# A change to a kernel

A Trainium2 kernel in raw Bass. Each change is traced through the code before it is run; then its result is given, and at the end why.

## The inputs

From the reference program:

~~~python
D_MODEL = 1024
BATCH = 1
SEQ = 256
DEPTH = 2
ATTN_HEAD_DIM = 64
ATTN_HEADS = D_MODEL // (2 * ATTN_HEAD_DIM)
ATTN_WIDTH = ATTN_HEADS * 2 * ATTN_HEAD_DIM
Q_BLOCK = 128
NUM_BUCKETS = 32
MAX_EXACT = NUM_BUCKETS // 2
MAX_DISTANCE = 128
SSD_D_INNER = 2 * D_MODEL
SSD_HEAD_DIM = 64
SSD_HEADS = SSD_D_INNER // SSD_HEAD_DIM
SSD_GROUPS = 4
SSD_D_STATE = 128
SSD_CONV = 4
SSD_CHUNK = 128
SSD_CONV_DIM = SSD_D_INNER + 2 * SSD_GROUPS * SSD_D_STATE
SSD_IN_DIM = 2 * SSD_D_INNER + 2 * SSD_GROUPS * SSD_D_STATE + SSD_HEADS
FFN_DIM = D_MODEL * 7 // 2
N_EXPERTS = 8
TOP_K = 2
NORM_EPS = 1e-6
kernel_name = "hybrid_diffattn_ssd_moe"
_drawn_inputs = setup_inputs
def setup_inputs(seed: int = 0) -> dict:
    key = jax.random.key(seed)
    ks = iter(jax.random.split(key, 40))
    n_even = (DEPTH + 1) // 2
    n_odd = DEPTH // 2
    def nrm(shape, scale):
        return jax.random.normal(next(ks), shape, jnp.float32) * scale
    def gain(shape):
        return 1.0 + nrm(shape, 0.02)
    dt0 = jnp.exp(jax.random.uniform(next(ks), (n_odd, SSD_HEADS), jnp.float32)
                  * (math.log(0.1) - math.log(0.001)) + math.log(0.001))
    dt_bias = dt0 + jnp.log(-jnp.expm1(-dt0))
    a_log = jnp.log(jax.random.uniform(next(ks), (n_odd, SSD_HEADS), jnp.float32, minval=1.0, maxval=16.0))
    return {
        "x": nrm((BATCH, SEQ, D_MODEL), 1.0),
        "rel_bias": nrm((NUM_BUCKETS, ATTN_HEADS), 0.5),
        "norm_mix": gain((DEPTH, D_MODEL)),
        "norm_ffn": gain((DEPTH, D_MODEL)),
        "attn_w_in": nrm((n_even, D_MODEL, 3 * ATTN_WIDTH), D_MODEL ** -0.5),
        "attn_q_gain": gain((n_even, ATTN_HEAD_DIM)),
        "attn_k_gain": gain((n_even, ATTN_HEAD_DIM)),
        "attn_lambda": nrm((n_even, 4, ATTN_HEAD_DIM), 0.1),
        "attn_subln": gain((n_even, 2 * ATTN_HEAD_DIM)),
        "attn_w_out": nrm((n_even, ATTN_WIDTH, D_MODEL), ATTN_WIDTH ** -0.5),
        "ffn_w_gate": nrm((n_even, D_MODEL, FFN_DIM), D_MODEL ** -0.5),
        "ffn_w_up": nrm((n_even, D_MODEL, FFN_DIM), D_MODEL ** -0.5),
        "ffn_w_down": nrm((n_even, FFN_DIM, D_MODEL), FFN_DIM ** -0.5),
        "ssd_w_in": nrm((n_odd, D_MODEL, SSD_IN_DIM), D_MODEL ** -0.5),
        "ssd_conv_w": nrm((n_odd, SSD_CONV, SSD_CONV_DIM), SSD_CONV ** -0.5),
        "ssd_conv_b": nrm((n_odd, SSD_CONV_DIM), 0.02),
        "ssd_dt_bias": dt_bias,
        "ssd_a_log": a_log,
        "ssd_d": gain((n_odd, SSD_HEADS)),
        "ssd_norm": gain((n_odd, SSD_D_INNER)),
        "ssd_w_out": nrm((n_odd, SSD_D_INNER, D_MODEL), SSD_D_INNER ** -0.5),
        "moe_router": nrm((n_odd, D_MODEL, N_EXPERTS), D_MODEL ** -0.5),
        "moe_w_gate": nrm((n_odd, N_EXPERTS, D_MODEL, FFN_DIM), D_MODEL ** -0.5),
        "moe_w_up": nrm((n_odd, N_EXPERTS, D_MODEL, FFN_DIM), D_MODEL ** -0.5),
        "moe_w_down": nrm((n_odd, N_EXPERTS, FFN_DIM, D_MODEL), FFN_DIM ** -0.5),
    }
def setup_inputs(seed=0):
    import zlib
    import numpy as np
    out = dict(_drawn_inputs(seed))
    spreads = {}
    factors = {}
    for name, (base, spread) in spreads.items():
        noise = np.random.default_rng([zlib.crc32(name.encode()), seed]).standard_normal(out[name].shape)
        drawn = base * np.exp(spread * noise) if base else spread * noise
        out[name] = __import__('jax').numpy.asarray(drawn.astype(out[name].dtype))
    for name, factor in factors.items():
        out[name] = (out[name] * factor).astype(out[name].dtype)
    return out
~~~

## The kernel

This version passes the check below. Parts that the changes do not touch are left out, as marked.

~~~python
import math
from contextlib import ExitStack
import numpy as np
import concourse.bass as bass
from concourse import mybir
F32 = mybir.dt.float32
F32R = mybir.dt.float32r
I32 = mybir.dt.int32
ALU = mybir.AluOpType
ACT = mybir.ActivationFunctionType
AX_X = mybir.AxisListType.X
P = 128
D = 1024
KD = D // P
T = 256
TT = T // P
HEADS = 8
HD = 64
# ... lines 19 to 21 left out
GROUPS = 4
NSTATE = 128
SH = 32
HPG = SH // GROUPS
E = 8
SLOTS = 96
# ... lines 28 to 36 left out
QUARTER = 1024
SLOT = 4096
# ... lines 39 to 45 stand in the diff
NCONST = _at
NORM_MIX, NORM_FFN, CONV_B, SSD_NORM, SUBLN, Q_GAIN, K_GAIN = 0, 16, 32, 56, 72, 73, 74
ROWS_B = 75
NDIST = 2 * P + P - 1
def constants():
    c = np.zeros((P, NCONST), np.float32)
    i = np.arange(P)
    def put(name, v):
        a, b = CONSTS[name]
        c[:, a:b] = v
    put("ident", np.eye(P))
    put("anti", np.eye(P)[::-1])
    put("mean_d", 1.0 / D)
    put("mean_hd", (i[:, None] // HD == i[None, :] // HD) / HD)
# ... lines 60 to 65 stand in the diff
    put("rank_of", (E - np.arange(E))[None, :])
    put("eps", EPS)
# ... lines 68 to 84 left out
class Chain:
    def __init__(self, eng, sem):
        self.eng, self.sem, self.n = eng, sem, 0
    def link(self, ins):
        self.n += 1
        ins.then_inc(self.sem, 1)
        self.eng.wait_ge(self.sem, self.n)
class Banks:
# ... lines 93 to 95 left out
        self.at = {}
    def plan(self, name, bank, tile=None):
        self.at[name] = (bank, self.count[bank], self.fulls[bank], tile)
        self.count[bank] += 1
        self.fulls[bank] += tile is None
    def claim(self, pe, name):
        b, k = self.at[name][:2]
        if k:
            pe.wait_ge(self.free[b], k)
    def finish(self, ins, name):
        assert self.at[name][3] is None
        ins.then_inc(self.full[self.at[name][0]], 1)
    def ready(self, eng, name):
        b, _, k, tile = self.at[name]
        if tile:
            self.tile_end(eng, tile)
        else:
            eng.wait_ge(self.full[b], k + 1)
    def release(self, ins, name):
        ins.then_inc(self.free[self.at[name][0]], 1)
    def released(self, eng, name):
        b, k = self.at[name][:2]
        eng.wait_ge(self.free[b], k + 1)
# ... lines 119 to 154 left out
def hybrid_trunk(nc, x, rel_bias, norm_mix, norm_ffn, attn_w_in, attn_q_gain, attn_k_gain, attn_lambda,
# ... lines 156 to 165 left out
    with ExitStack() as ctx:
        def sb(name, shape, dt=F32):
            return ctx.enter_context(nc.sbuf_tensor(name, shape, dt))
        def sem(name):
            return ctx.enter_context(nc.semaphore(name))
        cst = sb("cst", [P, NCONST])
# ... lines 172 to 175 left out
        small = sb("small", [P, 64])
# ... lines 177 to 182 left out
        def act_parts(at, *shape):
            names = " ".join("abcd"[:len(shape)])
# ... lines 185 to 190 stand in the diff
        ehidT_full = act_parts(4096, 2, 2, 4, P)
        hTg, ehidT = hTg_full[:, :, :, 0:SLOTS], ehidT_full[:, :, :, :, 0:SLOTS]
        HEAD = KD * T
        SLOT_AT = 3 * HEAD
# ... lines 195 to 201 left out
        def carve(spec, region, at, end):
            got = []
            for shape in spec:
                n = int(np.prod(shape))
                v = region[:, at:at + n]
                if len(shape) > 1:
                    names = " ".join("abc"[:len(shape)])
                    v = v.rearrange(f"p ({names}) -> p {names}", **{"abc"[i]: s for i, s in enumerate(shape)})
                got.append(v)
                at += n
            assert at <= end, (at, end)
            return got
        LAYER = (mem, HEAD, SLOT_AT + 3 * SLOT)
        qT, kT, V, oT, bias, A, L, lam_in, st, sqb, rq = carve(
            [(HEADS, T), (HEADS, T), (TT, D), (HEADS, T), (HEADS, T), (2, 384), (2, 2 * 384), (4 * HD,), (2, 16),
# ... lines 217 to 225 stand in the diff
        AT = slot_mem(3)[:, 0:HEADS * 384].rearrange("p (h n) -> p h n", h=HEADS)
        onehot, ubias = tables[0:BUCKETS + 1, 0:NDIST], tables[0:HEADS, 384:384 + NDIST]
# ... lines 228 to 254 left out
        def C(name, n=P):
            a, b = CONSTS[name]
            return cst[0:n, a:b]
        bank = [ctx.enter_context(nc.psum_tensor(f"bank{b}", [P, 512], F32)) for b in range(8)]
# ... lines 259 to 261 left out
        w_used = sem("w_used")
        def dense_tile_end(eng, tile):
            eng.wait_ge(w_used, 4 * DENSE[tile] + 4)
        B = Banks(full, free, dense_tile_end)
        DENSE_NORM = {("attn_out", 1): 1, ("ffn_down", NC_F - 1): 2}
        CONV_TILES = [("ssd_b", 0), ("ssd_c", 0)] + [("ssd_x", t) for t in range(4)]
        CORE_AT = {("ssd_x", 3): 0, ("ssd_z", 0): 1, ("ssd_z", 1): 2, ("ssd_z", 2): 3}
# ... lines 269 to 273 left out
        for at in range(28):
# ... lines 275 to 299 left out
        for b in range(4):
            B.plan(("ffn_acc", b), b, ("ffn_down", NC_F - 1) if b == 3 else None)
# ... lines 302 to 321 stand in the diff
        XNAT_BANK = {0: 5, 2: 6, 1: 7, 3: 0}
        B.plan("logits", 4)
# ... lines 324 to 375 left out
        h_ready = sem("h_ready")
        qk_sq, qk_rstd = sem("qk_sq"), sem("qk_rstd")
# ... lines 378 to 389 stand in the diff
        list_ready, this_ready = sem("list_ready"), sem("this_ready")
# ... lines 391 to 427 left out
        def _(sp):
            sp.dma_start(xin[:, :, :], x[0].rearrange("(a p) n -> p a n", p=P)).then_inc(in_x, 16)
            for q in range(4):
                sp.dma_start(quarter(view("attn_q", DENSE_SLOT[0]), q), quarter(SOURCE["attn_q"](0), q))\
                    .then_inc(in_first[q], 16)
                if q == 1:
                    sp.dma_start(cst[:, P:NCONST], const[:, P:NCONST]).then_inc(in_const, 16)
            for src, part, r0, c0 in (
# ... lines 436 to 443 left out
                sp.dma_start(rows[r0:r0 + n, part, c0:c0 + wd], src).then_inc(in_rows, 16)
            sp.dma_start(small[0:SH, 16:17], ssd_d[0].rearrange("(n a) -> n a", a=1)).then_inc(in_misc, 16)
            sp.dma_start(relb[0:BUCKETS, :], rel_bias).then_inc(in_misc, 16)
            sp.dma_start(onehot[:, :], hot).then_inc(in_misc, 16)
            sp.dma_start(lam_in, attn_lambda.rearrange("o a d -> o (a d)").broadcast_to([P, 4 * HD])).then_inc(in_lam, 16)
# ... lines 449 to 455 left out
            def job_tiles(e, job, first):
                for m, (kind, c) in enumerate(ET):
# ... lines 458 to 462 left out
                    elif slot < 3:
                        sp.wait_ge(y_ready, GROUPS)
# ... lines 465 to 477 left out
        def _(pool):
# ... lines 479 to 486 left out
            pool.dma_start(alog[:, 0, :], ssd_a_log[0:1, :].broadcast_to([P, SH])).then_inc(in_dt, 16)
            pool.dma_start(alog[:, 1, :], ssd_dt_bias[0:1, :].broadcast_to([P, SH])).then_inc(in_dt, 16)
# ... lines 489 to 497 left out
            for c in range(NC_F):
                for hf in range(2):
                    pool.wait_ge(gate_silu_done, 2 * c + hf + 1)
# ... lines 501 to 521 stand in the diff
            pool.wait_ge(token_rate, 1)
            pool.dma_start(gain_row, norm_ffn[1:2, :].broadcast_to([P, D])).then_inc(in_gain_row, 16)
# ... lines 524 to 557 left out
        def _(pe):
            def mm(o, lhsT, rhs, start, stop, shared=False):
                return nc.tensor.matmul(o, lhsT, rhs, start=start, stop=stop, skip_group_check=shared)
# ... lines 561 to 570 left out
            ones = sqT.rearrange("p k t -> p (k t)")
# ... lines 572 to 576 left out
            B.finish(nc.tensor.transpose(bank[2][:, 0:16], rows[0:16, 1, :], cst[0:16, 0:16]), "mix")
# ... lines 578 to 598 left out
            def project(tile, banks, q, fresh=None):
                if fresh and q == 0:
                    keep_busy(banks[0], 2)
                if fresh == 0 and q == 0:
                    keep_busy(banks[0], 3, 512, xin[:, 0, :])
                if fresh is not None:
                    pe.wait_ge(h_lo, 4 * fresh + q + 1)
                for j in range(2):
                    w = parts(tile, q, j)
                    k = 2 * q + j
                    for m in range(4):
                        last = three(bank[banks[m // 2]][:, (m % 2) * T:(m % 2 + 1) * T],
                                     [p[:, m * P:(m + 1) * P] for p in w], [h2[:, part, k, :] for part in range(2)],
                                     k == 0 and m % 2 == 0, k == KD - 1 and m % 2 == 1)
                last.then_inc(w_used, 1)
# ... lines 614 to 727 left out
            def step_products():
# ... lines 729 to 732 left out
                for tt in range(TT):
                    for k in range(KD):
                        last = mm(bank[1][:, tt * P:(tt + 1) * P], xT[:, k, tt * P:(tt + 1) * P],
                                  wdt[:, k, :].unsqueeze(1).broadcast_to([P, P // SH, SH]), k == 0, k == KD - 1)
                B.finish(last, "dt")
# ... lines 738 to 746 stand in the diff
                    B.claim(pe, ("xn", g, c))
                    for b in range(4):
                        last = nc.tensor.transpose(bank[B.at["xn", g, c][0]][:, b * P:(b + 1) * P],
                                                   xsT[:, 4 * g + b, c * P:(c + 1) * P], C("ident"))
# ... lines 751 to 760 stand in the diff
                    B.claim(pe, ("conv", 2 * t + hf))
                for q in range(4):
# ... lines 763 to 768 left out
                    project(tile, banks, q, 2 if t == 0 else None)
            for tile, g in CORE_AT.items():
# ... lines 771 to 815 stand in the diff
                        B.claim(pe, ("y_ms", g + 1))
# ... lines 817 to 946 left out
        def _(act):
# ... lines 948 to 951 left out
            def logs_and_exps():
                nc.scalar.preload_act_table_set("natural_log_exp_and_others")
# ... lines 954 to 993 left out
            def attention(at):
# ... lines 995 to 1003 left out
                if at in QK_MEAN_AT:
                    for hf in range(2):
# ... lines 1006 to 1011 left out
                        fn(rq[:, hf, :], rq[:, hf, :], ACT.Exp, scale=-0.5).then_inc(qk_rstd, 1)
# ... lines 1013 to 1016 left out
                if at in SCORES_AT:
                    h = SCORES_AT[at]
                    act.wait_ge(logit_ready, h + 1)
                    for m in range(2):
                        for qb in range(2):
                            a, n = m * 384 + qb * P, P + qb * P
                            j = 2 * m + qb
                            last = fn(L[:, h % 2, a:a + n], L[:, h % 2, a:a + n], ACT.Exp,
                                      bias=st[:, h % 2, 4 + j:5 + j], accum_out=st[:, h % 2, 8 + j:9 + j])
                    last.then_inc(p_ready, 1)
                if at in VALUES_AT:
                    b = VALUES_AT[at]
                    B.ready(act, ("o", b))
                    fn(qT[:, 2 * b:2 * b + 2, :], bank[VALUES_BANK[b]][:, :], ACT.Square).then_inc(o_sq, 1)
# ... lines 1031 to 1035 left out
                if at in O_MEAN_AT:
# ... lines 1037 to 1040 left out
                    fn(qT[:, 2 * b:2 * b + 2, :], qT[:, 2 * b:2 * b + 2, :], ACT.Exp, scale=-0.5).then_inc(o_rstd, 1)
            def silu_gate(c):
                for hf in range(2):
                    B.released(act, ("g", c, hf))
                    fn(sg[:, 2 * (c % 2) + hf, :], sg[:, 2 * (c % 2) + hf, :], ACT.Silu).then_inc(gate_silu_done, 1)
# ... lines 1046 to 1051 left out
            def conv_first_tap(t, halves):
                for i in halves:
                    B.released(act, ("conv", i))
                    if i >= 2:
                        act.wait_ge(conv_out, i - 1)
                    for j in range(2):
                        blk = conv_block(i) + j
                        last = fn(cvb[:, i % 2, j * T:(j + 1) * T], xr[:, i % 4, j * T:(j + 1) * T], ACT.Identity,
                                  bias=colB[:, CONV_B + blk:CONV_B + blk + 1], scale=colA[:, 72 + blk:73 + blk])
                    last.then_inc(conv_first, 1)
            def conv_silu(k):
                act.wait_ge(taps_done, k + 1)
                dest = BT if k < 2 else CT if k < 4 else xsT
                at = 2 * k - (0 if k < 2 else 4 if k < 4 else 8)
                fn(dest[:, at:at + 2, :], cvb[:, k % 2, :], ACT.Silu).then_inc(conv_out, 1)
            def ssd_decays():
                act.wait_ge(in_dt, 48)
                fn(alog[:, 0, :], alog[:, 0, :], ACT.Exp).then_inc(a_exp, 1)
# ... lines 1070 to 1091 stand in the diff
                        B.released(act, ("z", g, hf))
                    fn(zr[:, 4 * g:4 * g + 4, :], zr[:, 4 * g:4 * g + 4, :], ACT.Silu).then_inc(z_silu, 1)
            def gated_squares(groups):
                for g in groups:
                    act.wait_ge(gated, g + 1)
                    fn(zr[:, 4 * g:4 * g + 4, :], xsT[:, 4 * g:4 * g + 4, :], ACT.Square).then_inc(y_sq, 1)
            def y_rms(g):
                B.ready(act, ("y_ms", g))
                if g >= 2:
                    act.wait_ge(y_ready, g - 1)
                B.release(fn(rg[:, g % 2, :], bank[4 + g][:, 0:T], ACT.Ln, bias=C("eps")), ("y_ms", g))
                B.released(act, ("y_ms", g))
                fn(rg[:, g % 2, :], rg[:, g % 2, :], ACT.Exp, scale=-0.5).then_inc(y_rstd, 1)
            def y_hi(g):
                act.wait_ge(y_ready, g + 1)
                if g in (1, 2):
                    dense_tile_end(act, ("ssd_z", 3))
# ... lines 1109 to 1125 left out
            for n, (kind, t) in enumerate(DT):
# ... lines 1127 to 1139 left out
                if before == ("ffn_gate", 1):
                    hidden_hi(0)
# ... lines 1142 to 1162 stand in the diff
                    logs_and_exps()
                if before == ("ssd_z", 2):
# ... lines 1165 to 1179 left out
                    squares(1)
                if before == ("ffn_down", NC_F - 1):
# ... lines 1182 to 1187 stand in the diff
                    gated_squares([2])
                    nc.scalar.preload_act_table(ACT.Silu)
# ... lines 1190 to 1208 left out
                    silu_gate(0)
                if (kind, t) == ("ssd_c", 0):
# ... lines 1211 to 1216 stand in the diff
                if n == 0:
                    act.wait_ge(lam_dot, 2)
                    fn(small[:, 22:24], small[:, 20:22], ACT.Exp).then_inc(lam_exp, 1)
                if (kind, t) == ("ffn_down", NC_F - 2):
# ... lines 1221 to 1235 stand in the diff
                    gated_squares([3])
                    logs_and_exps()
            def router_turns():
# ... lines 1239 to 1248 left out
                fn(cj[:, :, JOBS + 1], squared, ACT.Exp, scale=-0.5).then_inc(token_rate, 1)
            def gathered_first():
                for half in range(2):
                    gather_ready(act, half, 0)
                    for q in range(4):
                        d = 4 * half + q
                        last = fn(hTg[:, 0, d, :], bank[1 + 2 * half][:, q * SLOTS:(q + 1) * SLOTS], ACT.Identity,
                                  scale=colB[:, NORM_FFN + KD + d:NORM_FFN + KD + d + 1])
                    last.then_inc(hg_hi, 1)
            def second_weight():
                act.wait_ge(top_diff, 1)
                fn(tw[:, 1, 0:TT], tw[:, 0, 0:TT], ACT.Exp).then_inc(top_exp, 1)
# ... lines 1261 to 1267 left out
            def copy_result(job, halves=(0, 1)):
# ... lines 1269 to 1271 left out
                for half in halves:
                    fn(ynat[0:SLOTS, half * 512:(half + 1) * 512], bank[4 + half][0:SLOTS, :], ACT.Identity,
                       scale=this_weight).then_inc(y_ready_e, 1)
            def job_body(job, first=False):
# ... lines 1276 to 1294 left out
                def hidden_hi(c):
                    job_ready(act, ("hidT", c), job)
                    nc.scalar.copy(ehidT[:, c % 2, 0, :, :], bank[6][:, 0:4 * SLOTS].rearrange("p (k n) -> p k n", k=4)).then_inc(hid_hi, 1)
# ... lines 1298 to 1323 left out
        def _(dve):
# ... lines 1325 to 1421 left out
            def attention(at):
# ... lines 1423 to 1442 left out
                if at in RAW_SCALE_AT:
                    t = RAW_SCALE_AT[at]
                    dve.wait_ge(rstd_ready, 1)
                    for hf in range(2):
# ... lines 1447 to 1449 left out
                        src = two(bank[2 * (t % 2) + hf][:, :])
                        rate = rstd[:, 0:T].unsqueeze(1).broadcast_to([P, 2, T])
                        if t % 2 == 0:
                            src, rate = (v.rearrange("p a (b t) -> p a b t", b=TT) for v in (src, rate))
# ... lines 1454 to 1462 left out
                if at in O_SCALE_AT:
# ... lines 1464 to 1469 left out
                    tt_(place[:, 1], oT[:, pair, :], place[:, 0].bitcast(F32), ALU.subtract).then_inc(o_lo, 1)
# ... lines 1471 to 1486 left out
            def step_sizes():
# ... lines 1488 to 1495 left out
                stt(out=dta[:, :, :], in0=dtv[:, :, :], scalar=-1.0, in1=dtv[:, :, :], op0=ALU.mult,
                    op1=ALU.max).then_inc(sp_abs, 1)
            def decays():
# ... lines 1499 to 1513 stand in the diff
                if i >= 4:
                    dve.wait_ge(taps_done, i - 3)
                B.release(per_token(two(xr[:, i % 4, :]), two(bank[B.at["conv", i][0]][:, :])), ("conv", i))
            def conv_taps(i):
                dve.wait_ge(conv_first, i + 1)
                for tap in range(3):
                    sh = 3 - tap
                    for j in range(2):
                        blk = conv_block(i) + j
                        o = cvb[:, i % 2, j * T + sh:(j + 1) * T]
                        last = stt(out=o, in0=xr[:, i % 4, j * T:(j + 1) * T - sh],
                                   scalar=colA[:, 24 * tap + blk:24 * tap + blk + 1], in1=o, op0=ALU.mult, op1=ALU.add)
                    if tap < 2:
                        link(last)
                last.then_inc(taps_done, 1)
            def core_inputs(g):
                for c in range(TT):
# ... lines 1531 to 1533 left out
                    B.release(tt_(xd[:, g % 2, c * 512:(c + 1) * 512].rearrange("p (h d) -> p h d", d=HD),
                                  bank[B.at["xn", g, c][0]][:, :].rearrange("p (h d) -> p h d", d=HD),
                                  dtv[:, c, g * HPG:(g + 1) * HPG].unsqueeze(2).broadcast_to([P, HPG, HD]), ALU.mult),
# ... lines 1537 to 1570 stand in the diff
                    for j in range(2):
                        blk = 4 * g + 2 * half + j
                        last = stt(out=xsT[:, blk, :], in0=xsT[:, blk, :], scalar=dcol[:, blk:blk + 1],
                                   in1=bank[1 + half][:, j * T:(j + 1) * T], op0=ALU.mult, op1=ALU.add)
                    B.release(last, ("y", g, half))
# ... lines 1576 to 1587 left out
            def sum_gated(groups):
                for g in groups:
                    dve.wait_ge(y_sq, g + 1)
                    link(tt_(zr[:, 4 * g:4 * g + 2, :], zr[:, 4 * g:4 * g + 2, :], zr[:, 4 * g + 2:4 * g + 4, :], ALU.add))
                    tt_(zr[:, 4 * g, :], zr[:, 4 * g, :], zr[:, 4 * g + 1, :], ALU.add).then_inc(y_sum, 1)
# ... lines 1593 to 1611 left out
            for n, (kind, t) in enumerate(DT):
# ... lines 1613 to 1638 left out
                if before[0] == "ffn_down" and before[1] < NC_F - 2:
# ... lines 1640 to 1647 stand in the diff
                    conv_scale(2 * i + 1)
                if (kind, t) in CORE_AT:
# ... lines 1650 to 1655 stand in the diff
                    raw_lo(DENSE_NORM[before], 2)
# ... lines 1657 to 1660 left out
                if n == 0:
                    raw_lo(0, 3)
# ... lines 1663 to 1674 stand in the diff
                    ssd_norm(2)
# ... lines 1676 to 1699 left out
                if (kind, t) == ("ssd_c", 0):
                    conv_scale(0)
# ... lines 1702 to 1707 stand in the diff
                if n in SPLIT_LAST:
# ... lines 1709 to 1717 left out
                if (kind, t) == ("ssd_c", 0):
                    decays()
                    conv_taps(1)
# ... lines 1721 to 1731 stand in the diff
                    conv_taps(10)
                if before == ("ssd_z", 1):
# ... lines 1734 to 1738 left out
            def first_lo(q):
# ... lines 1740 to 1743 left out
                tt_(lo, quarter(w, q), hi.bitcast(F32), ALU.subtract).then_inc(w_lo, 1)
# ... lines 1745 to 1767 left out
            ts_(oh[:, 2, :], above, 2.0, None, ALU.is_lt).then_inc(sel_ready, 1)
# ... lines 1769 to 1792 left out
            def pass_places():
# ... lines 1794 to 1796 left out
                V_.tensor_copy(flag[:, 1:2], flag[:, 0:1]).then_inc(flag_ready, 1)
# ... lines 1798 to 1960 left out
~~~

## The check

Each version is built for the chip and then run in the instruction-level simulator with its race detector on. The run must end, and the outputs must be finite and agree with the reference within bounds. A version can fail by a data race, a semaphore race, a deadlock, NaN or inf, wrong values, a read of memory that it has not written, or a refusal by the build. The simulator fills memory that was never written with NaN and refuses most reads of bytes that still belong to an earlier tile.

## Change 1, to the kernel above

~~~diff
--- before.py
+++ after.py
@@ -39,7 +39,7 @@
 CONSTS = {}
 _at = 0
 for _name, _n in (("ident", 128), ("anti", 128), ("mean_d", 128), ("mean_hd", 128), ("mean_v", 128),
-                  ("mean_g", 128), ("upto", 128), ("before", 128), ("ones", 128), ("slot_no", SLOTS),
+                  ("mean_g", 128), ("before", 128), ("upto", 128), ("ones", 128), ("upto_again", 128), ("slot_no", SLOTS),
                   ("rank_of", E), ("eps", 1), ("one", 1), ("odd_even", 128), ("pair_of", 16), ("token", 2)):
     CONSTS[_name] = (_at, _at + _n)
     _at += _n
@@ -60,6 +60,7 @@
     put("mean_v", 1.0 / P)
     put("mean_g", 1.0 / (DI // GROUPS))
     put("upto", i[:, None] <= i[None, :])
+    put("upto_again", i[:, None] <= i[None, :])
     put("before", i[:, None] < i[None, :])
     put("ones", 1.0)
     put("slot_no", np.arange(SLOTS)[None, :])
@@ -185,6 +186,8 @@
             at += SPLITS * 2 * QUARTER
             return split_mem[:, at:at + int(np.prod(shape))].rearrange(
                 f"p ({names}) -> p {names}", **{"abcd"[i]: n for i, n in enumerate(shape)})
+        spread_mem = sb("spread_mem", [2 * SH, T + SH], F32R)
+        acsT, pick = spread_mem[:, 0:T], spread_mem[:, T:T + SH]
         h2 = act_parts(0, 2, KD, T)
         in2 = [act_parts(at, 2, 4, T) for at in (4096, 0, 2048)]
         hTg_full = act_parts(2048, 2, KD, P)
@@ -217,9 +220,9 @@
              (2, 512), (2, 512)], *LAYER)
         hid, sg = carve([(2, 4 * T), (4, 512)], *LAYER)
         hid = hid.rearrange("p b (f t) -> p b f t", f=4)
-        (xsT, BT, CT, xd, xw, Bn, cbm, stS, dec, eC, cvb, wdt, dtv, dta, da, acs, w0, alog, rg) = carve(
-            [(16, T), (4, T), (4, T), (2, 2 * 512), (2, 512), (2, P), (2, 2 * P), (2, 512), (4, 512), (2, 512),
-             (2, 512), (KD, SH), (TT, SH), (TT, SH), (TT, SH), (TT, SH), (SH,), (2, SH), (2, T)], *LAYER)
+        (xsT, BT, CT, xd, cbm, mix, cvb, wdt, dtv, dta, da, acs, alog, rg) = carve(
+            [(16, T), (4, T), (4, T), (2, 2 * 512), (2, T + P), (HPG, T + P), (2, 512), (KD, SH), (TT, SH), (TT, SH),
+             (TT, 2 * SH), (TT, SH), (2, SH), (2, T)], *LAYER)
         zr = slot_mem(3).rearrange("p (b t) -> p b t", b=16)
         xr = slot_mem(3)[:, 2048:4096].rearrange("p (b n) -> p b n", b=4)
         xin = slot_mem(3)[:, 0:TT * D].rearrange("p (a b) -> p a b", a=TT)
@@ -302,20 +305,25 @@
         B.plan(("ms", 2), 0), B.plan("dt", 1), B.plan("acs", 2)
         for i in range(10):
             B.plan(("conv", i), 4 + i % 4, CONV_TILES[i // 2])
+        CORE_BANKS = [(0, 3), (4, 5), (0, 3), (4, 5)]
         for g in range(GROUPS):
-            B.plan(("xn", g, 0), 7), B.plan(("cb", g), 6), B.plan(("xn", g, 1), 4 if g else 1)
+            B.plan(("xn", g, 0), 7), B.plan(("cb", g), 6), B.plan(("xn", g, 1), 1)
+            for hf in range(2):
+                if g:
+                    B.plan(("z", g - 1, hf), CORE_BANKS[g][hf], ("ssd_z", g - 1))
+                else:
+                    B.plan(("conv", 10 + hf), CORE_BANKS[g][hf], CONV_TILES[5])
             if g:
-                B.plan(("z", g - 1, 0), 0, ("ssd_z", g - 1)), B.plan(("z", g - 1, 1), 3, ("ssd_z", g - 1))
-            else:
-                B.plan(("conv", 10), 0, CONV_TILES[5]), B.plan(("conv", 11), 3, CONV_TILES[5])
-            B.plan(("state", g), 1)
+                for half in range(2):
+                    B.plan(("y", g - 1, half), 1 + half)
             for half in range(2):
-                for c in range(TT):
-                    B.plan(("ab", g, half, c), 4 + 2 * half + c)
-            for half in range(2):
-                B.plan(("y", g, half), 1 + half)
+                for i in range(2):
+                    B.plan(("ab", g, half, i), 7 - i)
+        B.plan(("y_ms", 0), 0)
         B.plan(("z", 3, 0), 6, ("ssd_z", 3)), B.plan(("z", 3, 1), 7, ("ssd_z", 3))
-        for g in range(GROUPS):
+        for half in range(2):
+            B.plan(("y", 3, half), 1 + half)
+        for g in range(1, GROUPS):
             B.plan(("y_ms", g), 4 + g)
         for b in range(4):
             B.plan(("ssd_acc", b), b, ("ssd_out", 3) if b == 3 else None)
@@ -378,12 +386,10 @@
         lam_dot, lam_exp, lam_ready = sem("lam_dot"), sem("lam_exp"), sem("lam_ready")
         logit_ready, p_ready, attn_ready = sem("logit_ready"), sem("p_ready"), sem("attn_ready")
         o_sq, o_rstd, o_ready, o_hi, o_lo = sem("o_sq"), sem("o_rstd"), sem("o_ready"), sem("o_hi"), sem("o_lo")
-        sp_abs, sp_ln, a_exp, da_ready, w0_arg, w0_ready = (sem(n) for n in (
-            "sp_abs", "sp_ln", "a_exp", "da_ready", "w0_arg", "w0_ready"))
+        sp_abs, sp_ln, a_exp, da_ready, acs_hi = (sem(n) for n in (
+            "sp_abs", "sp_ln", "a_exp", "da_ready", "acs_hi"))
         conv_first, conv_out = sem("conv_first"), sem("conv_out")
-        xw_ready, arg1_ready, dec_ready, m_ready, ce_ready = (sem(n) for n in (
-            "xw_ready", "arg1_ready", "dec_ready", "m_ready", "ce_ready"))
-        cbm_ready = sem("cbm_ready")
+        dec_ready, m_ready = sem("dec_ready"), sem("m_ready")
         z_silu, gated, y_sq, y_sum, y_rstd, y_ready = (sem(n) for n in ("z_silu", "gated", "y_sq", "y_sum", "y_rstd", "y_ready"))
         top_diff, top_exp, sel_ready, flag_ready = (sem(n) for n in ("top_diff", "top_exp", "sel_ready", "flag_ready"))
         place_ready = sem("place_ready")
@@ -501,21 +507,6 @@
                     s_ = sg[:, 2 * (c % 2) + hf, :].rearrange("p (a t) -> p a t", a=2)
                     nc.gpsimd.tensor_tensor(s_, s_, rstd[:, 0:T].unsqueeze(1).broadcast_to([P, 2, T]),
                                             ALU.mult).then_inc(gate_scaled, 1)
-            pool.wait_ge(w0_ready, 1)
-            for g in range(GROUPS):
-                B.released(pool, ("xn", g, 0))
-                if g >= 2:
-                    B.ready(pool, ("state", g - 2))
-                nc.gpsimd.tensor_tensor(xw[:, g % 2, :].rearrange("p (h d) -> p h d", d=HD),
-                                        xd[:, g % 2, 0:512].rearrange("p (h d) -> p h d", d=HD),
-                                        w0[:, g * HPG:(g + 1) * HPG].unsqueeze(2).broadcast_to([P, HPG, HD]),
-                                        ALU.mult).then_inc(xw_ready, 1)
-                for half in range(2):
-                    B.released(pool, ("ab", g, half, 1))
-                    nc.gpsimd.tensor_tensor(eC[:, half, :].rearrange("p (h l) -> p h l", l=P),
-                                            eC[:, half, :].rearrange("p (h l) -> p h l", l=P),
-                                            CT[:, g, P:T].unsqueeze(1).broadcast_to([P, 4, P]),
-                                            ALU.mult).then_inc(ce_ready, 1)
             for i in XNAT_BANK:
                 B.released(pool, ("xnat", i))
             pool.dma_start(out[0].rearrange("(a p) n -> p a n", p=P), xnat[:, :, :]).then_inc(summed, 16)
@@ -738,9 +729,13 @@
             def decay_products():
                 B.claim(pe, "acs")
                 pe.wait_ge(da_ready, 1)
-                for c in range(TT):
-                    mm(bank[2][:, c * SH:(c + 1) * SH], C("upto"), da[:, c, :], True, True)
-                B.finish(mm(bank[2][:, 64:64 + SH], C("ones"), da[:, 0, :], True, True), "acs")
+                columns, by_head = bank[2][:, 0:TT * SH], bank[2][0:2 * SH, TT * SH:TT * SH + T]
+                mm(columns[:, 0:SH], C("upto"), da[:, 0, 0:SH], True, True)
+                mm(columns[:, SH:2 * SH], C("upto"), da[:, 1, 0:SH], True, False)
+                mm(columns[:, SH:2 * SH], C("ones"), da[:, 0, 0:SH], False, True)
+                upto_ones = cst[:, CONSTS["upto"][0]:CONSTS["ones"][1]]
+                mm(by_head, da[:, 0, :], upto_ones, True, False)
+                B.finish(mm(by_head[:, P:T], da[:, 1, :], C("upto"), False, True), "acs")
             def group_inputs(g):
                 pe.wait_ge(conv_out, 4 + 2 * g + 2)
                 for c in range(TT):
@@ -751,10 +746,28 @@
                     B.finish(last, ("xn", g, c))
                     if c == 0:
                         B.claim(pe, ("cb", g))
-                        for cc in range(TT):
-                            mm(bank[6][:, cc * P:(cc + 1) * P], BT[:, g, cc * P:(cc + 1) * P],
-                               CT[:, g, cc * P:(cc + 1) * P], True, True)
-                        B.finish(nc.tensor.transpose(bank[6][:, T:T + P], BT[:, g, 0:P], C("ident")), ("cb", g))
+                        mm(bank[6][:, 0:T], BT[:, g, 0:P], CT[:, g, :], True, True)
+                        B.finish(mm(bank[6][:, T:T + P], BT[:, g, P:T], CT[:, g, P:T], True, True), ("cb", g))
+            def spread(g, half):
+                B.released(pe, "acs")
+                for i in range(2):
+                    B.claim(pe, ("ab", g, half, i))
+                    for j in range(2):
+                        h = g * HPG + 4 * half + 2 * i + j
+                        last = mm(bank[7 - i][:, j * T:(j + 1) * T], pick[:, h:h + 1].broadcast_to([2 * SH, P]),
+                                  acsT, True, True)
+                    B.finish(last, ("ab", g, half, i))
+            def group_output(g):
+                for half in range(2):
+                    B.claim(pe, ("y", g, half))
+                    pe.wait_ge(m_ready, 2 * g + half + 1)
+                    for q in range(4):
+                        o = bank[1 + half][HD * (q % 2):HD * (q % 2 + 1), (q // 2) * T:(q // 2 + 1) * T]
+                        h = 4 * half + q
+                        mm(o, xd[:, g % 2, h * HD:(h + 1) * HD], mix[:, h, 0:T], True, False)
+                        last = mm(o[:, P:T], xd[:, g % 2, 512 + h * HD:512 + (h + 1) * HD], mix[:, h, T:T + P],
+                                  False, True)
+                    B.finish(last, ("y", g, half))
             for t, tile in enumerate(CONV_TILES[:-1]):
                 banks = (4 + (2 * t) % 4, 5 + (2 * t) % 4)
                 for hf in range(2):
@@ -771,45 +784,23 @@
                 group_inputs(g)
                 for hf in range(2):
                     B.claim(pe, ("z", g - 1, hf) if g else ("conv", 10 + hf))
-                for q in range(2):
-                    project(tile, (0, 3), q)
-                B.claim(pe, ("state", g))
-                B.released(pe, ("cb", g))
-                pe.wait_ge(xw_ready, g + 1)
-                B.finish(mm(bank[1][:, :], Bn[:, g % 2, :], xw[:, g % 2, :], True, True), ("state", g))
-                for half in range(2):
-                    for c in range(TT):
-                        B.claim(pe, ("ab", g, half, c))
-                        for q in range(4):
-                            h = g * HPG + 4 * half + q
-                            last = mm(bank[4 + 2 * half + c][:, q * P:(q + 1) * P],
-                                      da[:, c, h:h + 1].broadcast_to([P, P]), C("upto"), True, True)
-                        B.finish(last, ("ab", g, half, c))
-                for q in range(2, 4):
-                    project(tile, (0, 3), q)
-                B.released(pe, ("xn", g, 1))
-                B.released(pe, ("state", g))
-                for half in range(2):
-                    B.claim(pe, ("y", g, half))
-                    pe.wait_ge(m_ready, 4 * g + 2 * half + 2)
-                    pe.wait_ge(ce_ready, 2 * g + half + 1)
-                    for q in range(4):
-                        o = bank[1 + half][HD * (q % 2):HD * (q % 2 + 1), (q // 2) * T:(q // 2 + 1) * T]
-                        ch = (4 * half + q) * HD
-                        mm(o[:, 0:P], xd[:, g % 2, ch:ch + HD], dec[:, 2 * half, q * P:(q + 1) * P], True, True)
-                        mm(o[:, P:T], xd[:, g % 2, 512 + ch:512 + ch + HD], dec[:, 2 * half + 1, q * P:(q + 1) * P],
-                           True, False)
-                        last = mm(o[:, P:T], stS[:, g % 2, ch:ch + HD], eC[:, half, q * P:(q + 1) * P], False, True)
-                    B.finish(last, ("y", g, half))
+                for q in range(4):
+                    project(tile, CORE_BANKS[g], q)
+                    if q == 0 and g:
+                        group_output(g - 1)
+                    if q < 2:
+                        spread(g, q)
             B.claim(pe, ("y_ms", 0))
             pe.wait_ge(y_sq, 1)
             for b in range(4):
-                last = mm(bank[4][:, 0:T], C("mean_g"), zr[:, b, :], b == 0, b == 3)
+                last = mm(bank[0][:, 0:T], C("mean_g"), zr[:, b, :], b == 0, b == 3)
             B.finish(last, ("y_ms", 0))
             for hf in range(2):
                 B.claim(pe, ("z", 3, hf))
             for q in range(4):
                 project(("ssd_z", 3), (6, 7), q)
+                if q == 0:
+                    group_output(3)
             def mean_of_next_group(g):
                 def at(q):
                     if q == 0 and g < GROUPS - 1:
@@ -1070,22 +1061,28 @@
                 act.wait_ge(sp_abs, 1)
                 chain.link(fn(dta[:, :, :], dta[:, :, :], ACT.Exp, scale=-1.0))
                 fn(dta[:, :, :], dta[:, :, :], ACT.Ln, bias=C("one")).then_inc(sp_ln, 1)
-            def core(g):
-                B.ready(act, ("state", g))
-                if g >= 2:
-                    B.ready(act, ("y", g - 2, 1))
-                B.release(nc.scalar.copy(stS[:, g % 2, :], bank[1][:, :]), ("state", g))
-                for half in range(2):
-                    for c in range(TT):
-                        if c == 0:
-                            B.released(act, ("ab", g, half, 0))
-                        else:
-                            act.wait_ge(arg1_ready, 2 * g + half + 1)
-                        fn(dec[:, 2 * half + c, :], dec[:, 2 * half + c, :], ACT.Exp).then_inc(dec_ready, 1)
-                    B.ready(act, ("ab", g, half, 1))
-                    if g:
-                        B.ready(act, ("y", g - 1, half))
-                    B.release(fn(eC[:, half, :], bank[4 + 2 * half + 1][:, :], ACT.Exp), ("ab", g, half, 1))
+            def decay_rows():
+                for i in range(2):
+                    nc.scalar.copy(pick[i * SH:(i + 1) * SH, :], cst[i * SH:(i + 1) * SH, i * SH:(i + 1) * SH])
+                B.ready(act, "acs")
+                nc.scalar.copy(acsT, bank[2][0:2 * SH, TT * SH:TT * SH + T]).then_inc(acs_hi, 1)
+            def core(g, half):
+                B.released(act, "acs")
+                if g:
+                    B.ready(act, ("y", g - 1, 1))
+                for i in range(2):
+                    B.ready(act, ("ab", g, half, i))
+                    for j in range(2):
+                        h = 4 * half + 2 * i + j
+                        src = bank[7 - i][:, j * T:(j + 1) * T]
+                        fn(mix[:, h, 0:T], src, ACT.Relu, bias=acs[:, 0, g * HPG + h:g * HPG + h + 1], scale=-1.0)
+                        last = fn(mix[:, h, T:T + P], src[:, P:T], ACT.Relu,
+                                  bias=acs[:, 1, g * HPG + h:g * HPG + h + 1], scale=-1.0)
+                    B.release(last, ("ab", g, half, i))
+                for i in range(2):
+                    B.released(act, ("ab", g, half, i))
+                o = mix[:, 4 * half:4 * half + 4, :]
+                fn(o, o, ACT.Exp, scale=-1.0).then_inc(dec_ready, 1)
             def gate_silu(groups):
                 for g in groups:
                     for hf in range(2):
@@ -1142,21 +1139,14 @@
                 if before[0] == "ffn_down" and before[1] < NC_F - 2:
                     hidden_hi(before[1] + 1)
                 if before == ("ssd_c", 0):
-                    act.wait_ge(w0_arg, 1)
-                    fn(w0, w0, ACT.Exp).then_inc(w0_ready, 1)
+                    decay_rows()
                     conv_silu(0)
-                if before in CONV_TILES:
+                if before in CONV_TILES[1:-1]:
                     i = CONV_TILES.index(before)
-                    if i:
-                        if i == 5:
-                            nc.scalar.preload_act_table(ACT.Silu)
-                        conv_silu(2 * i - 1)
-                        conv_first_tap(i, (2 * i, 2 * i + 1))
-                        if i == 5:
-                            logs_and_exps()
-                if before == ("ssd_z", 0):
-                    nc.scalar.preload_act_table(ACT.Silu)
-                    conv_silu(10)
+                    conv_silu(2 * i - 1)
+                    conv_first_tap(i, (2 * i, 2 * i + 1))
+                if before == ("ssd_x", 3):
+                    conv_first_tap(5, (10,))
                 if before == ("ssd_z", 1):
                     nc.scalar.preload_act_table(ACT.Silu)
                     gate_silu([0, 1])
@@ -1182,6 +1172,16 @@
                     raw_hi(2, 2)
                     raw_hi(2, 3)
                     squares(2)
+                if before == ("ssd_x", 3):
+                    nc.scalar.preload_act_table(ACT.Silu)
+                    conv_silu(9)
+                    conv_first_tap(5, (11,))
+                    logs_and_exps()
+                if before == ("ssd_z", 0):
+                    nc.scalar.preload_act_table(ACT.Silu)
+                    conv_silu(10)
+                    conv_silu(11)
+                    logs_and_exps()
                 if before == ("ssd_z", 2):
                     gated_squares([1])
                 if before == ("ssd_z", 3):
@@ -1211,6 +1211,11 @@
                     logs_and_exps()
                     token_rms(2, T + TT)
                     conv_first_tap(0, (0, 1))
+                if (kind, t) == ("ssd_x", 3):
+                    conv_silu(8)
+                    logs_and_exps()
+                if (kind, t) in CORE_AT:
+                    core(CORE_AT[kind, t], 0)
                 attention(4 * n + 2)
                 split(n + 1, 1)
                 attention(4 * n + 3)
@@ -1221,15 +1226,10 @@
                     hidden_hi(NC_F - 1)
                 if (kind, t) == ("ssd_c", 0):
                     ssd_decays()
-                if before in CONV_TILES[1:-1]:
+                if before in CONV_TILES[1:-2]:
                     conv_silu(2 * CONV_TILES.index(before))
-                if (kind, t) == ("ssd_x", 3):
-                    logs_and_exps()
-                if before == ("ssd_z", 0):
-                    conv_silu(11)
-                    logs_and_exps()
                 if (kind, t) in CORE_AT:
-                    core(CORE_AT[kind, t])
+                    core(CORE_AT[kind, t], 1)
                 if before == ("ssd_z", 1):
                     gated_squares([0])
                 if before == ("ssd_z", 3):
@@ -1499,15 +1499,16 @@
                 dve.wait_ge(sp_ln, 1)
                 link(stt(out=dtv[:, :, :], in0=dtv[:, :, :], scalar=0.0, in1=dta[:, :, :], op0=ALU.max, op1=ALU.add))
                 dve.wait_ge(a_exp, 1)
-                stt(out=da[:, :, :], in0=dtv[:, :, :], scalar=-1.0,
-                    in1=alog[:, 0, :].unsqueeze(1).broadcast_to([P, TT, SH]), op0=ALU.mult,
-                    op1=ALU.mult).then_inc(da_ready, 1)
+                for c in range(TT):
+                    last = stt(out=da[:, c, :].rearrange("p (i h) -> p i h", i=2),
+                               in0=dtv[:, c, :].unsqueeze(1).broadcast_to([P, 2, SH]), scalar=-1.0,
+                               in1=alog[:, 0, :].unsqueeze(1).broadcast_to([P, 2, SH]), op0=ALU.mult, op1=ALU.mult)
+                last.then_inc(da_ready, 1)
             def decay_sums():
-                B.ready(dve, "acs")
+                dve.wait_ge(acs_hi, 1)
                 link(V_.tensor_copy(acs[:, :, :], bank[2][:, 0:TT * SH].rearrange("p (c h) -> p c h", c=TT)))
-                link(tt_(w0, bank[2][:, 64:64 + SH], acs[:, 0, :], ALU.subtract))
-                B.release(V_.tensor_copy(small[:, 30:31], small[:, 24:25]), "acs")
-                V_.tensor_copy(small[:, 31:32], small[:, 24:25]).then_inc(w0_arg, 1)
+                B.release(tt_(acsT[SH:2 * SH, :], bank[2][SH:2 * SH, TT * SH:TT * SH + T],
+                              acsT[SH:2 * SH, :].bitcast(F32), ALU.subtract), "acs")
             def conv_scale(i):
                 dve.wait_ge(rstd_ready, 3)
                 B.ready(dve, ("conv", i))
@@ -1537,34 +1538,12 @@
                               ("xn", g, c))
                     if c == 0:
                         B.ready(dve, ("cb", g))
-                        if g >= 2:
-                            B.ready(dve, ("state", g - 2))
-                        tt_(cbm[:, g % 2, :].rearrange("p (c l) -> p c l", l=P),
-                            bank[6][:, 0:T].rearrange("p (c l) -> p c l", l=P),
-                            C("upto").unsqueeze(1).broadcast_to([P, TT, P]), ALU.mult).then_inc(cbm_ready, 1)
-                        B.release(V_.tensor_copy(Bn[:, g % 2, :], bank[6][:, T:T + P]), ("cb", g))
-            def core(g):
-                for half in range(2):
-                    for c in range(TT):
-                        B.ready(dve, ("ab", g, half, c))
-                        if g and c == 0:
-                            B.ready(dve, ("y", g - 1, half))
-                        for q in range(4):
-                            h = g * HPG + 4 * half + q
-                            last = ts_(dec[:, 2 * half + c, q * P:(q + 1) * P],
-                                       bank[4 + 2 * half + c][:, q * P:(q + 1) * P], acs[:, c, h:h + 1], 0.0,
-                                       ALU.subtract, ALU.min)
-                        if c == 0:
-                            B.release(last, ("ab", g, half, 0))
-                        else:
-                            last.then_inc(arg1_ready, 1)
-                dve.wait_ge(cbm_ready, g + 1)
-                for half in range(2):
-                    for c in range(TT):
-                        dve.wait_ge(dec_ready, 4 * g + 2 * half + c + 1)
-                        o = dec[:, 2 * half + c, :].rearrange("p (h l) -> p h l", l=P)
-                        tt_(o, o, cbm[:, g % 2, c * P:(c + 1) * P].unsqueeze(1).broadcast_to([P, 4, P]),
-                            ALU.mult).then_inc(m_ready, 1)
+                        B.release(tt_(cbm[:, g % 2, :], bank[6][:, 0:T + P],
+                                      cst[:, CONSTS["upto"][0]:CONSTS["upto_again"][1]], ALU.mult), ("cb", g))
+            def core(g, half):
+                dve.wait_ge(dec_ready, 2 * g + half + 1)
+                o = mix[:, 4 * half:4 * half + 4, :]
+                tt_(o, o, cbm[:, g % 2, :].unsqueeze(1).broadcast_to([P, 4, T + P]), ALU.mult).then_inc(m_ready, 1)
             def skip(g):
                 for half in range(2):
                     B.ready(dve, ("y", g, half))
@@ -1640,8 +1619,6 @@
                     hidden_lo(before[1] + 1)
                 if before == ("ssd_z", 3):
                     scale_z(3)
-                if before in CORE_AT:
-                    skip(CORE_AT[before])
                 if before in CONV_TILES[1:-1]:
                     i = CONV_TILES.index(before)
                     conv_scale(2 * i)
@@ -1650,6 +1627,10 @@
                     core_inputs(CORE_AT[kind, t])
                 if before in CONV_TILES[1:-1]:
                     conv_taps(2 * i)
+                if before == ("ssd_x", 3):
+                    conv_taps(9)
+                if before == ("ssd_z", 0):
+                    conv_taps(11)
                 if before == ("ssd_out", 0):
                     sum_gated([3])
                 if before in (("attn_out", 1), ("ffn_down", NC_F - 1)):
@@ -1663,12 +1644,12 @@
                     sum_squares(0)
                 if before in (("attn_out", 1), ("ffn_down", NC_F - 1)):
                     raw_lo(DENSE_NORM[before], 3)
-                if before == ("ssd_z", 0):
-                    conv_taps(11)
                 if before == ("ssd_z", 1):
                     gate([0])
                 if before == ("ssd_z", 2):
                     ssd_norm(0)
+                if before in CORE_AT:
+                    skip(CORE_AT[before])
                 if before == ("ssd_z", 3):
                     ssd_norm(1)
                 if before == ("ssd_out", 0):
@@ -1702,6 +1683,8 @@
                     conv_scale(1)
                     conv_taps(0)
                     step_sizes()
+                if (kind, t) in CORE_AT:
+                    core(CORE_AT[kind, t], 0)
                 if n not in SPLIT_LAST:
                     attention(4 * n + 2)
                 scores(4 * n + 3)
@@ -1721,11 +1704,10 @@
                 if before in CONV_TILES[1:-2]:
                     conv_taps(2 * CONV_TILES.index(before) + 1)
                 if (kind, t) in CORE_AT:
-                    core(CORE_AT[kind, t])
+                    core(CORE_AT[kind, t], 1)
                 if (kind, t) == ("ssd_x", 3):
                     conv_scale(10)
                     conv_scale(11)
-                    conv_taps(9)
                 if kind == "ssd_z" and t < 3:
                     scale_z(t)
                 if before == ("ssd_x", 3):
~~~

### Trace

1. The hunks, in order.
- `CONSTS`: "before" and "upto" swap, "upto_again" is added (+128 columns of `cst`), and `constants()` fills it.
- `spread_mem`: new F32R [64, 288], split into `acsT` and `pick`.
- SSD carve: `xw, Bn, stS, dec, eC, w0` go, `mix` comes, and `cbm`, `da` widen.
- Bank plan: `CORE_BANKS`, ab on 7/6, z alternating (0,3)/(4,5), `("y_ms", 0)` on bank 0.
- Semaphores: seven names dropped or replaced, `acs_hi` new.
- Pool: the `xw`/`eC` loop is removed.
- PE: `decay_products`, `group_inputs`, new `spread` and `group_output`, the CORE_AT loop, y_ms 0 into bank 0.
- ACT: `decay_rows`, `core(g, half)`, conv turns moved.
- DVE: `da`, `decay_sums`, `cbm`, `core(g, half)`, `skip` and taps moved.

2. Constants. Columns upto, ones, upto_again are adjacent, so `upto_ones` is 256 wide and the `cbm` mask is 384 wide. Bank 6 holds B0·C for 256 tokens, then B1·C1 for 128. The masks upto | ones | upto fit source chunk 0 to tokens 0..255 and chunk 1 to tokens 128..255. `put("upto_again", ...)` writes the new columns and `cst[:, P:NCONST]` loads them. Closed.

3. Carve space. The new list sums to 8192 + 768 + 3072 + 1024 + 256 + 64 + 64 + 128 + 64 + 64 + 512 = 14208 floats, and the region is 16384. It fits. Offsets move: `wdt` to 13056..13312, `alog` to 13632..13696. Do these meet attention buffers? The attention carve puts `sqb` at 12832..13856 and `rq` at 13856..14880, so both now lie in `sqb`; before, `wdt` began at 15104 and `alog` at 15648, clear of `rq`. The `alog` DMAs on Pool stand before its gate loop. Whether a wait on attention precedes them is in lines 479 to 486, left out, so a race here is possible and not shown.

4. `decay_products`, bank 2. Columns 0:64 take inclusive sums, the second chunk adding `C("ones")` times `da` of chunk 0. `by_head` is [64, 256] at columns 64..319. `da` holds each head twice, so rows 0..31 and 32..63 agree. The start of `by_head` clears written-bits for the bank, but the column groups are finished, so their data stays (the Trainium skill's PSUM page: bits are cleared, not data). The last product then accumulates on columns P:T, whose bits are set. Closed.

5. `acsT` and `pick`. ACT writes `pick` from identity blocks at partitions 0 and 32, then copies `bank[2]` to `acsT` and increments `acs_hi`. DVE waits `acs_hi` 1, copies `acs`, and rewrites rows 32..63 as full minus hi with one PSUM input. The release of "acs" comes last, and PE's `spread` and ACT's `core` both take `B.released(..., "acs")`. ACT's queue is FIFO, so `pick` precedes the `acs_hi` increment. Hi plus lo over K=64 gives the head's running sum. Closed.

6. `core` arithmetic. ACT forms Relu(acs_s − acs_t), then Exp with scale −1, giving exp(acs_t − acs_s) for t ≥ s. The DVE mask zeroes the rest, finite because Relu bounds the argument. `dec_ready` rises once per half, and DVE waits `2 * g + half + 1`: 1, 2 for g=0, 5 and 6 for g=2, 8 at the end. `m_ready` and `group_output` count alike. Closed.

7. Bank order. Bank 7 in g=1: xn(1,0), ab(1,0,0), ab(1,1,0); PE claims in that order. Bank 1: xn(g,1), then y(g−1,0). PE at g=1 does `group_inputs(1)`, q=0, `group_output(0)`, `spread(1,0)`. DVE does `core_inputs(1)`, releasing xn(1,1), before `skip(0)`, so `group_output(0)` can claim bank 1, and `skip(0)` precedes `core(1,0)`. For g=3, z(2) claims banks 4 and 5 after z(0) was released by `scale_z(0)`. At the tail, y(3) is produced after q=0 of z(3), whose banks 6 and 7 need only ab(3,1,·) released by ACT. No cycle appears in the printed lines.

8. Conv turns. Iteration ssd_x 3 runs `conv_silu(7)`, first taps 8 and 9, then `conv_silu(8)`. Iteration ssd_z 0 runs first tap 10, `conv_silu(9)` after DVE's `conv_taps(9)`, then first tap 11. `cvb` reuse is held by `act.wait_ge(conv_out, i - 1)`: 9 for tap 10, 10 for tap 11. PE's `group_inputs(2)` wants 10 and `group_inputs(3)` wants 12, reached by silu 9 and 11. Closed.

9. `y_ms`. The plan now has `B.plan(("y_ms", 0), 0)`, and PE writes `mm(bank[0][:, 0:T], C("mean_g"), zr[:, b, :], b == 0, b == 3)`, finishing on `full[0]`. Who reads it? ACT's `y_rms(g)` does `B.ready(act, ("y_ms", g))` and then `fn(rg[:, g % 2, :], bank[4 + g][:, 0:T], ACT.Ln, bias=C("eps"))`. No hunk touches `y_rms`. With g=0 the wait is on bank 0's semaphore, but the operand is `bank[4]`. For g=1..3 the plan still gives 5, 6, 7, so those agree.

10. What bank 4 holds then. `CORE_BANKS[3]` is (4, 5), so tile ("ssd_z", 2) was projected into banks 4 and 5 in the last CORE_AT trip, before PE's y_ms 0 matmuls. The plan has no later user of bank 4 before `y_rms(0)`; y_ms 1..3 use 5..7. The bank is written memory, and the ACT wait on `full[0]` follows those PE writes in PE's order, since the Trainium skill's PSUM page says matmuls complete in program order. So there is no unwritten read, and no write race with PE.

11. The values. `bank[4][:, 0:T]` holds the raw z projection: products of the hidden state with zero-mean `ssd_w_in`, of both signs. Ln of a negative number plus eps (1e-6) is NaN. The following Exp keeps NaN in `rg[:, 0, :]`, and the scaling of group 0 carries it into the SSD output and on to the result. Where z is positive the rate is finite but wrong.

12. Could another access of bank 4 come first as a fault? DVE reads z(2) there in `scale_z(2)`; the order of that read against `y_rms(0)` rests on left-out turns. Two reads are no write race, though the skill calls two engines in one bank a collision. This is only possible.

13. Weighing. The certain fault is `y_rms(0)` reading `bank[4 + g]` while y_ms 0 sits in bank 0; it happens on every schedule and puts negative inputs into Ln. A race of the moved `wdt`/`alog` against `sqb` would be met earlier, but hangs on unseen Pool lines. The forecast is NaN on the way to the output.

Verdict before the run: it produces NaN or inf (chance of passing: 3 in 100).

### Result

The version failed with a data race.

~~~text
PsumBankConflict: PSUM bank conflict (core 0): Activation READ(bank4) and the earlier DVE READ(bank4) both use PSUM bank 4, partitions 0-31, and nothing orders them: the earlier instruction is DVE instruction #523 and engine Activation is only synchronized with DVE instructions through #514.
Prior Instruction I-11417 : DVE TensorTensor wait:S[w_used]>=152 out=[dt.float32@mem_set+20480:[[34816, 128], [1, 512]]] in=[dt.float32@bank4_set:[[512, 128], [1, 512]], dt.float32@rstd_set:[[258, 128], [0, 2], [1, 256]]] op=AluOpType.mult  update:S[free4]++1
Current Instruction I-9143 : ACT Activation wait:S[full0]>=8 out=[dt.float32@mem_set+15744:[[34816, 128], [1, 256]]] in=[dt.float32@bank4_set:[[512, 128], [1, 256]], dt.float32@cst_set+1384:[[1532, 128], [1, 1]], 1, 0] func=ActivationFunctionType.Ln  update:S[free0]++1
~~~

## Trying a fix

Steps 9 and 12 found it. ACT's `Ln` waits `full0`>=8 for y_ms 0 and increments `free0`, yet reads bank4. DVE instruction #523, releasing `free4`, is unordered with it. The `Ln` operand must follow `B.at`; `scale_z` needs no extra wait.

~~~diff
--- before.py
+++ after.py
@@ -1097,5 +1097,5 @@
                 if g >= 2:
                     act.wait_ge(y_ready, g - 1)
-                B.release(fn(rg[:, g % 2, :], bank[4 + g][:, 0:T], ACT.Ln, bias=C("eps")), ("y_ms", g))
+                B.release(fn(rg[:, g % 2, :], bank[B.at["y_ms", g][0]][:, 0:T], ACT.Ln, bias=C("eps")), ("y_ms", g))
                 B.released(act, ("y_ms", g))
                 fn(rg[:, g % 2, :], rg[:, g % 2, :], ACT.Exp, scale=-0.5).then_inc(y_rstd, 1)
~~~

For g=0 the operand becomes bank 0, which PE claimed after z(1)'s release and finished on the awaited semaphore; for g=1..3 the lookup still gives banks 5, 6 and 7. No count and no space changes. The mean of positive squares is a valid input to Ln. The remaining risk is a later fault in left-out turns, such as the `ssd_acc` claim or the tail order, or the accuracy of the hi and lo split. It looks small. Chance of passing: 87 in 100.

The patched version passed the check.

The patched version passed the check, though it was not run on a chip. The pass confirms that reading the planned bank is enough: no wait was added, and no overlap or part of the change is given up. It is a cure. The risks in the forecast, the `ssd_acc` claim, the tail order and the split's accuracy, did not fail this check. PE's hand-written `bank[0][:, 0:T]` for y_ms 0 agrees with the plan, but would be safer taken from `B.at` too.

## Why change 1 failed

The rule is the Trainium skill's PSUM page: two engines must not access one bank in the same 32-partition quadrant at once, reads against reads included. Before the change the plan put `("y_ms", g)` on `4 + g` for every g. PE's claim waited for that bank's earlier releases, and ACT's wait on PE's finish carried that order to the bank it read.

On a chip, if the reads overlap, the page reports an error and wrong data; in any case the Ln reads z values instead of means.

The trace in hindsight. Steps 9 and 10 found the cause. Step 12 named the kind of fault that stopped the run but left it as "only possible", saying "Two reads are no write race". The checker needs only a missing order, and the wait on bank 0's semaphore orders ACT only after DVE instructions through #514, not after the read of bank 4 in `scale_z(2)`, #523. Step 13 then ranked NaN first, although the conflict is met when the Ln executes, before any NaN can reach an output. The run stopped there, so it did not show the NaN.

Step 3's offsets are right: the attention carve's list puts `sqb` at 12832..13856, where `wdt` and `alog` now lie. The patched version keeps the same SSD carve, so the suspected race there did not stop the check. Step 1 miscounts the semaphores: six names are dropped (`w0_arg`, `w0_ready`, `xw_ready`, `arg1_ready`, `ce_ready`, `cbm_ready`), not seven.

To carry over. When a plan entry moves to another PSUM bank, search every reader and writer for a bank index computed by hand, and test the wait against each other engine's access to the bank really accessed, reads included.
